# A change to a kernel

A Trainium2 kernel in Tile. Each change is traced through the code before it is run; then its result is given, and at the end why.

## The inputs

From the reference program:

~~~python
D_MODEL = 1024
BATCH = 1
SEQ = 256
DEPTH = 2
HEAD_DIM = 64
N_NSA_HEADS = 8
N_NSA_KV = 2
NSA_GROUP = N_NSA_HEADS // N_NSA_KV
N_FOX_HEADS = 8
MIX_WIDTH = (N_NSA_HEADS + N_FOX_HEADS) * HEAD_DIM
N_BRANCH = 3
CMP_LEN = 32
CMP_STRIDE = 16
CMP_HIDDEN = 256
SEL_BLOCK = 64
SEL_TOPK = 16
WINDOW = 512
Q_BLOCK = 128
SEL_Q_BLOCK = 32
ROPE_THETA = 500000.0
ROPE_DIMS = HEAD_DIM // 4
D_FF = 4 * D_MODEL
NORM_EPS = 1e-6
NEG_INF = -1e30
FORCED_SCORE = 1e4
NSA_Q_COLS = N_NSA_HEADS * HEAD_DIM
KV_COLS = N_NSA_KV * HEAD_DIM
NSA_GATE_COLS = N_NSA_HEADS * N_BRANCH
FOX_COLS = N_FOX_HEADS * HEAD_DIM
FOX_F_COLS = N_FOX_HEADS
COL_SIZES = (NSA_Q_COLS, KV_COLS, KV_COLS, KV_COLS, KV_COLS, KV_COLS, KV_COLS, NSA_GATE_COLS, FOX_COLS, FOX_COLS, FOX_COLS, FOX_F_COLS)
IN_COLS = NSA_Q_COLS + 6 * KV_COLS + NSA_GATE_COLS + 3 * FOX_COLS + FOX_F_COLS
kernel_name = "nsa_fox_hymba_sandwich_trunk"
_drawn_inputs = setup_inputs
def setup_inputs(seed: int = 0) -> dict:
    key = jax.random.key(seed)
    ks = jax.random.split(key, 22)
    f32 = jnp.float32
    nrm = lambda k, shape, fan_in: jax.random.normal(k, shape, f32) * (fan_in ** -0.5)
    small = lambda k, shape, sc: sc * jax.random.normal(k, shape, f32)
    gain = lambda k: 1.0 + 0.05 * jax.random.normal(k, (DEPTH, D_MODEL), f32)
    cmp_in = CMP_LEN * HEAD_DIM
    return {
        "x": jax.random.normal(ks[0], (BATCH, SEQ, D_MODEL), f32),
        "w_in": nrm(ks[1], (DEPTH, D_MODEL, IN_COLS), D_MODEL),
        "b_nsa_gate": small(ks[2], (DEPTH, NSA_GATE_COLS), 0.01),
        "b_forget": jax.random.uniform(ks[3], (DEPTH, N_FOX_HEADS), f32, minval=1.0, maxval=6.0),
        "cmp_pos_k": small(ks[4], (DEPTH, CMP_LEN, HEAD_DIM), 0.1),
        "cmp_w1_k": nrm(ks[5], (DEPTH, cmp_in, CMP_HIDDEN), cmp_in),
        "cmp_b1_k": small(ks[6], (DEPTH, CMP_HIDDEN), 0.01),
        "cmp_w2_k": nrm(ks[7], (DEPTH, CMP_HIDDEN, HEAD_DIM), CMP_HIDDEN),
        "cmp_b2_k": small(ks[8], (DEPTH, HEAD_DIM), 0.01),
        "cmp_pos_v": small(ks[9], (DEPTH, CMP_LEN, HEAD_DIM), 0.1),
        "cmp_w1_v": nrm(ks[10], (DEPTH, cmp_in, CMP_HIDDEN), cmp_in),
        "cmp_b1_v": small(ks[11], (DEPTH, CMP_HIDDEN), 0.01),
        "cmp_w2_v": nrm(ks[12], (DEPTH, CMP_HIDDEN, HEAD_DIM), CMP_HIDDEN),
        "cmp_b2_v": small(ks[13], (DEPTH, HEAD_DIM), 0.01),
        "w_out": nrm(ks[14], (DEPTH, MIX_WIDTH, D_MODEL), MIX_WIDTH),
        "w_up": nrm(ks[15], (DEPTH, D_MODEL, D_FF), D_MODEL),
        "w_down": nrm(ks[16], (DEPTH, D_FF, D_MODEL), D_FF),
        "g_pre_mix": gain(ks[17]),
        "g_post_mix": gain(ks[18]),
        "g_pre_mlp": gain(ks[19]),
        "g_post_mlp": gain(ks[20]),
    }
def setup_inputs(seed=0):
    import zlib
    import numpy as np
    out = dict(_drawn_inputs(seed))
    spreads = {}
    factors = {'b_nsa_gate': 26.762,
     'cmp_pos_k': 6.475,
     'cmp_b1_k': 64.0,
     'cmp_b2_k': 64.0,
     'cmp_b1_v': 8.0,
     'cmp_b2_v': 5.165}
    for name, (base, spread) in spreads.items():
        noise = np.random.default_rng([zlib.crc32(name.encode()), seed]).standard_normal(out[name].shape)
        drawn = base * np.exp(spread * noise) if base else spread * noise
        out[name] = __import__('jax').numpy.asarray(drawn.astype(out[name].dtype))
    for name, factor in factors.items():
        out[name] = (out[name] * factor).astype(out[name].dtype)
    return out
~~~

## The kernel

This version passes the check below.

~~~python
from contextlib import ExitStack
import numpy as np
import concourse.bass as bass
import concourse.tile as tile
from concourse import mybir
F32 = mybir.dt.float32
F32R = mybir.dt.float32r
AF = mybir.ActivationFunctionType
OP = mybir.AluOpType
PSUM = bass.MemoryType.PSUM
P = 128
D = 1024
S = 256
NT = 2
DEPTH = 2
HD = 64
FF = 4096
NIN = 2848
NEG = -1e30
PRIO = 400
EPS = 1e-6
SEGS = ((0, 128, 0), (128, 384, 1))
GELU_C = 1.5957691216057308
C_ID, C_ROPE, C_SID, C_TRI, C_MASK, C_CM, C_M01, C_ROW, C_SEL, C_END = np.cumsum(
    [0, 128, 64, 32, 256, 256, 32, 32, 8, 8]).tolist()
def constants():
    c = np.zeros((P, C_END), np.float32)
    i = np.arange(P)
    c[:, C_ID:C_ID + P] = np.eye(P)
    causal = np.where(i[None, :] <= i[:, None], 0.0, NEG)
    c[:, C_MASK + 128:C_MASK + 256] = causal
    c[:, C_TRI:C_TRI + 128] = i[:, None] <= i[None, :]
    c[:, C_TRI + 128:C_TRI + 256] = 1.0
    inv = np.float32(500000.0) ** (-np.arange(8, dtype=np.float32) * np.float32(2.0) / np.float32(16.0))
    for t in range(NT):
        ang = (i + t * P).astype(np.float32)[:, None] * inv[None, :].astype(np.float32)
        o = C_ROPE + 32 * t
        c[:, o:o + 8] = c[:, o + 8:o + 16] = np.cos(ang)
        c[:, o + 16:o + 24] = -np.sin(ang)
        c[:, o + 24:o + 32] = np.sin(ang)
        ok = (16 * np.arange(16) + 31)[None, :] <= (i + t * P)[:, None]
        c[:, C_CM + 16 * t:C_CM + 16 * t + 16] = np.where(ok, 0.0, NEG)
        c[:, C_M01 + 16 * t:C_M01 + 16 * t + 16] = ok
    for h in range(8):
        c[16 * h:16 * h + 16, C_ROW + h] = 1.0
        c[h, C_SEL + h] = c[64 + h, C_SEL + h] = 1.0
    for m in range(32):
        c[m::32, C_SID + m] = 1.0
    return c
class Weights:
    LOADS, SPLITS = 7, 2
    def __init__(self, nc, pool, units):
        self.nc, self.pool, self.units = nc, pool, units
        self.raw, self.done = {}, {}
        self.loaded = self.cut = 0
    def load(self, upto):
        while self.loaded <= min(upto, len(self.units) - 1):
            i = self.loaded
            self.loaded += 1
            kind, shape, src = self.units[i]
            raw = self.pool.tile([P] + shape, F32, name="wraw", tag="raw", bufs=self.LOADS - self.SPLITS)
            self.nc.sync.dma_start(raw, src)
            self.raw[i] = raw
    def split(self, upto):
        while self.cut <= min(upto, len(self.units) - 1):
            i = self.cut
            self.cut += 1
            kind, shape, src = self.units[i]
            raw = self.raw.pop(i)
            if kind == "raw":
                self.done[i] = raw
                continue
            hi = self.pool.tile([P] + shape, F32R, name="whi", tag="whi", bufs=6)
            lo = self.pool.tile([P] + shape, F32R, name="wlo", tag="wlo", bufs=6)
            self.nc.scalar.activation(hi, raw, AF.Copy)
            self.nc.vector.tensor_sub(lo, raw, hi.bitcast(F32))
            self.done[i] = (hi, lo)
    def get(self, i):
        self.load(i + self.SPLITS)
        self.split(i + self.SPLITS)
        self.load(i + self.LOADS)
        return self.done.pop(i)
def body(tc, A, consts_in, out):
    with ExitStack() as ctx:
        sb = ctx.enter_context(tc.tile_pool(name="sb", bufs=1))
        wp = ctx.enter_context(tc.tile_pool(name="wp", bufs=1))
        pp = ctx.enter_context(tc.tile_pool(name="pp", bufs=1, space=PSUM))
        trunk(tc, A, consts_in, out, sb, wp, pp)
def trunk(tc, A, consts_in, out, sb, wp, pp):
    nc = tc.nc
    def psum(tag):
        return pp.tile([P, 512], F32, name=tag, tag=tag, bufs={"acc": 4, "s": 3, "o": 1}[tag])
    def small(shape, name, bufs=2):
        return sb.tile(shape, F32, name=name, tag=name, bufs=bufs)
    units, index = [], {}
    def add_unit(key, shape, src, kind="split"):
        index[key] = len(units)
        units.append((kind, shape, src))
    PARTS = [(0, 2), (2, 4), (4, 6), (6, 8)]
    FIRST = [(0, 1), (1, 2), (2, 4), (4, 6), (6, 8)]
    parts_of = lambda l, c: FIRST if (l, c) == (0, 0) else PARTS
    CHUNKS = [(512, 1024), (1024, 1312), (0, 512), (1312, 1824), (1824, 2336), (2336, 2848)]
    RIDES = {}
    seq = [(1, 2), (1, 3), (2, 0), (2, 1), (2, 2), (2, 3), (3, 0), (3, 1)]
    for j, cq in enumerate(seq):
        RIDES[cq] = ("kv"[j // 4], j % 4)
    for l in range(DEPTH):
        w_in = A["w_in"][l].rearrange("(k p) n -> p k n", p=P)
        for c, (a, b) in enumerate(CHUNKS):
            for q, (k0, k1) in enumerate(parts_of(l, c)):
                add_unit((l, "in", c, q), [k1 - k0, b - a], w_in[:, k0:k1, a:b])
                if (c, q) in RIDES:
                    s, j = RIDES[c, q]
                    w1 = A["cmp_w1_" + s][l].rearrange("(k p) n -> p k n", p=P)
                    add_unit((l, "w1" + s, j), [4, 256], w1[:, 4 * j:4 * j + 4, :], "raw")
        wo = A["w_out"][l].rearrange("(k p) n -> p k n", p=P)
        for k in range(8):
            add_unit((l, "out", k), [1, D], wo[:, k:k + 1, :])
        wu = A["w_up"][l].rearrange("(k p) n -> p k n", p=P)
        wd = A["w_down"][l].rearrange("(k p) n -> p k n", p=P)
        def up_units(fc):
            for q in range(4):
                add_unit((l, "up", fc, q), [2, 512],
                         wu[:, 2 * q:2 * q + 2, fc * 512:fc * 512 + 512])
        up_units(0)
        for fc in range(8):
            if fc < 7:
                up_units(fc + 1)
            for q in range(4):
                add_unit((l, "dn", fc, q), [1, D], wd[:, 4 * fc + q:4 * fc + q + 1, :])
    W = Weights(nc, wp, units)
    def weight(*key):
        return W.get(index[key])
    nc.scalar.preload_act_table_set("natural_log_exp_and_others")
    X = [sb.tile([P, D], F32, name=f"x{t}") for t in range(NT)]
    cst = sb.tile([P, C_END], F32, name="cst")
    ident = cst[:, C_ID:C_ID + P]
    xin = A["x"][0].rearrange("(t p) d -> t p d", p=P)
    grow = sb.tile([P, D], F32, name="grow", tag="gain", bufs=2)[0:1, :]
    nc.sync.dma_start(grow, A["g_pre_mix"][0:1, :])
    nc.sync.dma_start(cst[:, :P], consts_in[:, :P])
    for n in range(2):
        nc.sync.dma_start(X[0][:, n * 512:n * 512 + 512], xin[0][:, n * 512:n * 512 + 512])
    W.load(1)
    nc.sync.dma_start(X[1], xin[1])
    W.load(3)
    nc.sync.dma_start(cst[:, P:C_TRI], consts_in[:, P:C_TRI])
    W.load(4)
    eps_t = small([P, 1], "eps", 1)
    nc.vector.memset(eps_t, EPS)
    one_t = small([P, 1], "one", 1)
    nc.vector.memset(one_t, 1.0)
    ones_row = small([1, P], "ones_row", 1)
    nc.vector.memset(ones_row, 1.0)
    kst = {}
    kbd = sb.tile([P, 2, 2, 16], F32, name="kbd")
    nc.vector.memset(kbd, 0.0)
    for s in "kv":
        kst[s] = sb.tile([P, 16, 2, 16], F32, name="kst" + s)
        nc.vector.memset(kst[s][:, 8:, :, 15:16], 0.0)
    lf = [sb.tile([P, 72], F32, name=f"lf{t}") for t in range(NT)]
    for t in range(NT):
        nc.vector.memset(lf[t], 0.0)
    def load_gain(name, l):
        g = sb.tile([P, D], F32, name=name, tag="gain", bufs=2)
        nc.sync.dma_start(g, A[name][l].partition_broadcast(P))
        return g
    def load_params(l):
        rows = small([37, P], "rows", 1)
        nc.sync.dma_start(rows, A["rows"][l])
        bias = small([P, 96], "bias")
        nc.sync.dma_start(bias, A["bias"][l].partition_broadcast(P))
        w2t = small([P, 2, 2, 2, HD], "w2", 1)
        nc.sync.dma_start(w2t, A["w2"][l])
        return rows, bias, {"k": w2t[:, 0], "v": w2t[:, 1]}
    tokt = lambda name: sb.tile([P, 512], F32, name=name, tag="tok", bufs=4)
    def mm3(ps, a, b, start, stop, check=True):
        for j, (u, v) in enumerate(((0, 0), (0, 1), (1, 0))):
            nc.tensor.matmul(ps, a[u], b[v], start=start and j == 0, stop=stop and j == 2,
                             skip_group_check=not check)
    def split(src, dst):
        nc.scalar.activation(dst[0], src, AF.Copy)
        nc.vector.tensor_sub(dst[1], src, dst[0].bitcast(F32))
    def rsqrt_into(v, tag):
        y = small([P, 1], tag + "y", 4)
        nc.scalar.activation(y, v, AF.Ln, bias=eps_t)
        nc.scalar.activation(y, y, AF.Exp, scale=-0.5)
        t = small([P, 1], tag + "t", 4)
        nc.vector.tensor_scalar(t, v, EPS, -0.5, op0=OP.add, op1=OP.mult)
        nc.vector.scalar_tensor_tensor(t, y, t, y, op0=OP.mult, op1=OP.mult)
        r = small([P, 1], tag + "r", 4)
        nc.vector.scalar_tensor_tensor(r, t, 1.5, y, op0=OP.add, op1=OP.mult)
        return r
    def rstd_of_x(t, tag):
        junk = small([P, 512], "rl").bitcast(mybir.dt.bfloat16)
        ssq = small([P, 1], tag + "s")
        nc.scalar.activation(junk, X[t], AF.Square, scale=1.0 / 32.0, accum_out=ssq)
        return rsqrt_into(ssq, tag)
    def new_xT():
        return [sb.tile([P, 8, S], F32R, name=f"xT{j}", tag=f"xT{j}", bufs=1) for j in range(2)]
    half = lambda n: slice(n * 512, n * 512 + 512)
    def to_xT(t, n, xg, xT):
        ps = psum("s")
        for k in range(4):
            nc.tensor.transpose(ps[:, k * P:k * P + P], xg[:, k * P:k * P + P], ident)
        split(ps.rearrange("p (k n) -> p k n", k=4), [y[:, 4 * n:4 * n + 4, t * P:t * P + P] for y in xT])
    def pre_gain(g_post, g_next):
        xo = []
        for t in range(NT):
            xo.append(sb.tile([P, D], F32, name="xo", tag="xo", bufs=2))
            nc.vector.tensor_mul(xo[t], X[t], g_next)
        nc.vector.tensor_mul(g_next, g_next, g_post)
        return g_next, xo
    def sandwich(t, acc, g_post, pre=None, xT=None, r4=None, r2=None, store=None):
        sq = small([P, 2], "sq")
        m = small([P, D], "pm", 1)
        mg = small([P, D], "pmg", 1) if pre else None
        for n in range(2):
            junk = small([P, 512], "rl")
            nc.scalar.activation(junk, acc[n], AF.Square, scale=1.0 / 32.0, accum_out=sq[:, n:n + 1])
            if pre:
                nc.vector.tensor_mul(mg[:, half(n)], acc[n], pre[0][:, half(n)])
            else:
                nc.vector.tensor_mul(m[:, half(n)], acc[n], g_post[:, half(n)])
        v = small([P, 1], "ss")
        if r4 is None:
            nc.vector.tensor_add(v, sq[:, 0:1], sq[:, 1:2])
        else:
            nc.vector.tensor_scalar(v, sq[:, 0:1], sq[:, 1:2], r4, op0=OP.add, op1=OP.mult)
        r = rsqrt_into(v, "pn")
        if r2 is not None:
            rr = small([P, 1], "pnrr", 4)
            nc.vector.tensor_mul(rr, r, r2)
            r = rr
        if pre:
            xg = []
            for n in range(2):
                xg.append(tokt("xg"))
                for c in (0, 256):
                    a = n * 512 + c
                    nc.vector.scalar_tensor_tensor(xg[n][:, c:c + 256], mg[:, a:a + 256], r, pre[1][t][:, a:a + 256],
                                                   op0=OP.mult, op1=OP.add)
            yield
            for n in range(2):
                to_xT(t, n, xg[n], xT)
            yield
            for n in range(2):
                nc.vector.tensor_mul(m[:, half(n)], acc[n], g_post[:, half(n)])
        for n in range(2):
            nc.vector.scalar_tensor_tensor(X[t][:, half(n)], m[:, half(n)], r, X[t][:, half(n)],
                                           op0=OP.mult, op1=OP.add)
            if store is not None:
                nc.sync.dma_start(store[:, half(n)], X[t][:, half(n)])
        yield
    def rope(dst, src, t, nh):
        o = C_ROPE + 32 * t
        cc = cst[:, None, o:o + 16].to_broadcast([P, nh, 16])
        ns = cst[:, None, o + 16:o + 24].to_broadcast([P, nh, 8])
        sn = cst[:, None, o + 24:o + 32].to_broadcast([P, nh, 8])
        t1 = small([P, 8, 16], "rope1")[:, :nh, :]
        t2 = small([P, 8, 16], "rope2")[:, :nh, :]
        nc.vector.tensor_mul(t1[:, :, 0:8], src[:, :, 8:16], ns)
        nc.vector.tensor_mul(t1[:, :, 8:16], src[:, :, 0:8], sn)
        nc.vector.tensor_mul(t2, src[:, :, 0:16], cc)
        nc.vector.tensor_add(dst[:, :, 0:16], t2, t1)
    qT_tile = lambda name: sb.tile([P, 4, S], F32, name=name, tag="qT", bufs=3)
    heads = lambda x: x.rearrange("p (h d) -> p h d", d=HD)
    gps = [psum("acc") for n in range(2)]
    for n in range(2):
        nc.tensor.matmul(gps[n], ones_row, grow[:, half(n)], start=True, stop=True)
    xT = new_xT()
    for n in range(2):
        xg = tokt("xg")
        nc.vector.tensor_mul(xg, X[0][:, half(n)], gps[n])
        to_xT(0, n, xg, xT)
    selr = sb.tile([P, 8], F32R, name="selr")
    r_mix = [None, None]
    carry = None
    for l in range(DEPTH):
        first = l == 0
        if first:
            params = load_params(0)
            nc.sync.dma_start(cst[:, C_TRI:], consts_in[:, C_TRI:])
        rows, bias, w2 = params
        smT = small([P, 37], "smT", 1)
        posT = {"k": smT[:, 0:16], "v": smT[:, 16:32]}
        b1T = smT[:, 32:36]
        b2k = smT[:, 36:37]
        kv_tok, kS, kW, q_tok, q_rot = ([None] * 2 for _ in range(5))
        vS, vW, fV, gate = ([None] * 2 for _ in range(4))
        T = {}
        oT = {}
        accs = {}
        def dup(dst, src, r):
            nc.scalar.activation(dst.rearrange("p (h j d) -> p h j d", j=2, d=HD),
                                 heads(src)[:, :, None, :].to_broadcast([P, src.shape[1] // HD, 2, HD]),
                                 AF.Copy, scale=r)
        def evac0(t, ps):
            r = r_mix[t]
            kv_tok[t] = tokt("kv_tok")
            dup(kv_tok[t], ps[:, 0:256], r)
            kS[t] = small([P, 256], "kS")
            dup(kS[t], ps[:, 256:384], r)
            vS[t] = small([P, 128], "vS")
            nc.vector.tensor_scalar(vS[t], ps[:, 384:512], r, None, op0=OP.mult)
            rope(heads(kS[t]), heads(kS[t]), t, 4)
        def evac1(t, ps):
            r = r_mix[t]
            kW[t] = small([P, 256], "kW")
            dup(kW[t], ps[:, 0:128], r)
            z = small([P, 32], "z")
            nc.vector.scalar_tensor_tensor(z, ps[:, 256:288], r, bias[:, 0:32], op0=OP.mult, op1=OP.add)
            vW[t] = small([P, 128], "vW")
            nc.vector.tensor_scalar(vW[t], ps[:, 128:256], r, None, op0=OP.mult)
            zf = z[:, 24:32]
            a = small([P, 8], "absz")
            nc.vector.scalar_tensor_tensor(a, zf, -1.0, zf, op0=OP.mult, op1=OP.max)
            gate[t] = small([P, 24], "gate")
            nc.scalar.activation(gate[t], z[:, 0:24], AF.Exp, scale=-1.0)
            nc.scalar.activation(a, a, AF.Exp, scale=-1.0)
            nc.scalar.activation(a, a, AF.Ln, bias=one_t)
            m = small([P, 8], "minz")
            nc.vector.tensor_scalar(m, zf, 0.0, -8.0, op0=OP.min, op1=OP.mult)
            rope(heads(kW[t]), heads(kW[t]), t, 4)
            nc.vector.tensor_scalar(gate[t], gate[t], 1.0, None, op0=OP.add)
            nc.vector.reciprocal(gate[t], gate[t])
            for o in (0, 64):
                nc.vector.scalar_tensor_tensor(lf[t][:, o:o + 8], a, 8.0, m, op0=OP.mult, op1=OP.add)
        def evac2(t, ps):
            q_tok[t], q_rot[t] = tokt("q_tok"), tokt("q_rot")
            nc.scalar.activation(q_tok[t], ps, AF.Copy, scale=r_mix[t])
            nc.vector.tensor_scalar(q_rot[t], ps, r_mix[t], None, op0=OP.mult)
            rope(heads(q_rot[t]), heads(q_tok[t]), t, 8)
        def evac_tok(name):
            def f(t, ps):
                if name == "fV":
                    fV[t] = sb.tile([P, 512], F32, name="fV", tag="fV", bufs=2)
                    nc.scalar.activation(fV[t], ps, AF.Copy, scale=r_mix[t])
                else:
                    T[name, t] = tokt(name)
                    if t:
                        nc.scalar.activation(T[name, t], ps, AF.Copy, scale=r_mix[t])
                    else:
                        nc.vector.tensor_scalar(T[name, t], ps, r_mix[t], None, op0=OP.mult)
            return f
        def transpose_into(dst, src, t, eng):
            ps = psum("s")
            for j in range(4):
                nc.tensor.transpose(ps[:, j * P:j * P + P], src[:, j * P:j * P + P], ident)
            o = dst[:, :, t * P:t * P + P]
            i = ps.rearrange("p (j n) -> p j n", j=4)
            if eng:
                nc.scalar.activation(o, i, AF.Copy)
            else:
                nc.vector.tensor_copy(o, i)
        def k_transpose(src):
            ps = psum("s")
            for g in range(2):
                for t in range(NT):
                    nc.tensor.transpose(ps[:, g * S + t * P:g * S + t * P + P], src[t][:, g * P:g * P + P], ident)
            kT = small([P, 2, S], "kT")
            nc.scalar.activation(kT, ps.rearrange("p (g n) -> p g n", g=2), AF.Copy)
            return kT
        def gather_blocks(si):
            s = "kv"[si]
            ps = psum("s")
            for g in range(2):
                for t in range(NT):
                    nc.tensor.transpose(ps[:, g * S + t * P:g * S + t * P + P],
                                        kv_tok[t][:, (2 * si + g) * P:(2 * si + g) * P + P], ident)
            for g in range(2):
                src = ps[:, g * S:g * S + S].rearrange("p (c i j) -> p i c j", c=16, j=2)
                for j in range(2):
                    h = slice(j * HD, j * HD + HD)
                    nc.vector.tensor_add(kst[s][h, 0:8, g, :], src[h, :, :, j],
                                         posT[s][h, 0:8, None].to_broadcast([HD, 8, 16]))
                    nc.vector.tensor_add(kst[s][h, 8:16, g, 0:15], src[h, :, 1:16, j],
                                         posT[s][h, 8:16, None].to_broadcast([HD, 8, 15]))
        def hidden_part(s, q):
            if q == 0:
                T["hid"] = psum("o")
            w1 = weight(l, "w1" + s, q)
            for c in range(4):
                i = 4 * q + c
                nc.tensor.matmul(T["hid"][32 * c:32 * c + 32, :256],
                                 kst[s][:, i, :, :].rearrange("p g n -> p (g n)"), w1[:, c, :],
                                 start=q == 0, stop=q == 3, tile_position=(0, 32 * c))
            if q == 3:
                T["hs" + s] = small([P, 256], "hs")
                nc.vector.tensor_copy(T["hs" + s], T["hid"][:, :256])
        def hidden_T(s):
            si = "kv".index(s)
            pT = psum("s")
            for c in range(2):
                nc.tensor.matmul(pT[:, c * 32:c * 32 + 32], T["hs" + s][:, c * P:c * P + P],
                                 cst[:, C_SID:C_SID + 32], start=True, stop=True)
            u = small([P, 2, 32], "gu")
            nc.vector.tensor_add(u, pT[:, :64].rearrange("p (c n) -> p c n", c=2),
                                 b1T[:, 2 * si:2 * si + 2, None].to_broadcast([P, 2, 32]))
            z = small([P, 2, 32], "gz")
            nc.vector.tensor_mul(z, u, u)
            nc.vector.tensor_scalar(z, z, 0.044715, 1.0, op0=OP.mult, op1=OP.add)
            nc.vector.tensor_mul(z, z, u)
            nc.scalar.activation(z, z, AF.Exp, scale=-GELU_C)
            T["gu" + s], T["gz" + s] = u, z
        def hidden_gelu(s):
            u, z = T["gu" + s], T["gz" + s]
            nc.vector.tensor_scalar(z, z, 1.0, None, op0=OP.add)
            nc.vector.reciprocal(z, z)
            h = small([P, 2, 32], "gh")
            nc.vector.tensor_mul(h, u, z)
            T["gh" + s] = h
            if s == "v":
                hv = small([P, 2, 2, 4, 16], "hv", 1)
                for c in range(2):
                    nc.vector.tensor_copy(hv[:, c], h[:, c].rearrange("p (g n) -> p g n", g=2)[
                        :, :, None, :].to_broadcast([P, 2, 4, 16]))
                T["hv"] = hv
        def compressed_k():
            ps = psum("s")
            for c in range(2):
                nc.tensor.matmul(ps[:, 0:32], w2["k"][:, c].rearrange("p j d -> p (j d)"), T["ghk"][:, c, :],
                                 start=c == 0, stop=c == 1)
            for j in range(2):
                hh = slice(j * HD, j * HD + HD)
                nc.vector.tensor_scalar(kbd[hh, :, j, :], ps[hh, 0:32].rearrange("p (g n) -> p g n", g=2),
                                        b2k[hh], None, op0=OP.add)
        def compressed_v():
            ps = psum("s")
            for c in range(2):
                nc.tensor.matmul(ps[:, 0:128], T["hv"][:, c].rearrange("p g r n -> p (g r n)"),
                                 w2["v"][:, c].rearrange("p j d -> p (j d)"), start=c == 0, stop=c == 1)
            vf = small([P, 2, HD], "vf", 1)
            nc.vector.tensor_add(vf, ps[:, 0:128].rearrange("p (j d) -> p j d", j=2),
                                 bias[:, None, 32:96].to_broadcast([P, 2, HD]))
            vbig = small([P, 4, 2, HD], "vbig", 1)
            for p in range(4):
                nc.vector.tensor_mul(vbig[:, p], vf, cst[:, C_ROW + 2 * p:C_ROW + 2 * p + 2, None].to_broadcast(
                    [P, 2, HD]))
            T["vbig"] = vbig
        b8 = lambda x: x.to_broadcast([P, 8, 16])
        def compressed_scores(t):
            ps = psum("s")
            for p in range(4):
                nc.tensor.matmul(ps[:, p * 32:p * 32 + 32], T["qT"][:, p, t * P:t * P + P],
                                 kbd[:, p // 2].rearrange("p j n -> p (j n)"), start=True, stop=True)
            s = small([P, 8, 16], "cs")
            nc.vector.tensor_add(s, ps[:, :128].rearrange("p (h n) -> p h n", h=8),
                                 b8(cst[:, None, C_CM + 16 * t:C_CM + 16 * t + 16]))
            mx = small([P, 8], "cmx")
            nc.vector.tensor_reduce(mx, s, axis=mybir.AxisListType.X, op=OP.max)
            nc.vector.tensor_sub(s, s, b8(mx[:, :, None]))
            nc.scalar.activation(s, s, AF.Exp, scale=0.125)
            T["cs", t] = s
        def compressed_scale(t):
            s = T["cs", t]
            sm = small([P, 8], "csm")
            nc.vector.tensor_reduce(sm, s, axis=mybir.AxisListType.X, op=OP.add)
            nc.vector.reciprocal(sm, sm)
            nc.vector.tensor_mul(sm, sm, gate[t].rearrange("p (h b) -> p h b", b=3)[:, :, 0])
            nc.vector.tensor_mul(s, s, b8(cst[:, None, C_M01 + 16 * t:C_M01 + 16 * t + 16]))
            nc.vector.tensor_mul(s, s, b8(sm[:, :, None]))
        def compressed_T():
            ps2 = psum("s")
            for t in range(NT):
                nc.tensor.transpose(ps2[:, t * P:t * P + P], T["cs", t].rearrange("p h n -> p (h n)"), ident)
            T["pcT"] = small([P, S], "pcT", 1)
            nc.scalar.activation(T["pcT"], ps2[:, :S], AF.Copy)
        def forget_sums():
            ps = psum("s")
            nc.tensor.matmul(ps[:72, :S], lf[0], cst[:, C_TRI:C_TRI + S], start=True, stop=False)
            nc.tensor.matmul(ps[:72, P:S], lf[1], cst[:, C_TRI:C_TRI + P], start=False, stop=True)
            cum = sb.tile([72, S], F32R, name="cum", tag="cum", bufs=1)
            nc.scalar.activation(cum, ps[:72, :S], AF.Copy)
            nc.vector.tensor_sub(cum[64:72], ps[64:72, :S], cum[64:72].bitcast(F32))
            T["cum"] = cum
        def in_chunk(c, evac, by_token=False):
            n = CHUNKS[c][1] - CHUNKS[c][0]
            parts = parts_of(l, c)
            ps = [None, None]
            ws = {}
            def piece(t, k, hi, lo, k0):
                if k == 0:
                    ps[t] = psum("acc")
                mm3(ps[t][:, :n], [y[:, k, t * P:t * P + P] for y in xT], (hi[:, k - k0, :], lo[:, k - k0, :]),
                    k == 0, k == 7)
            if by_token:
                for t in range(NT):
                    for q, (k0, k1) in enumerate(parts):
                        if t == 0:
                            ws[q] = weight(l, "in", c, q)
                        for k in range(k0, k1):
                            piece(t, k, *ws[q], k0)
                            yield
                    evac(t, ps[t])
                    yield
                return
            for q, (k0, k1) in enumerate(parts):
                w = weight(l, "in", c, q)
                for k in range(k0, k1):
                    for t in range(NT):
                        piece(t, k, *w, k0)
                        yield
                if (c, q) in RIDES:
                    hidden_part(*RIDES[c, q])
                    yield
            for t in range(NT):
                evac(t, ps[t])
            yield
        def out_k(k, ts=(0, 1), w=None):
            hi, lo = w or weight(l, "out", k)
            kind = "nsa" if k < 4 else "fox"
            for t in ts:
                for n in range(2):
                    if k == 0:
                        accs[t, n] = psum("acc")
                    mm3(accs[t, n], [oT[kind, j][:, k % 4, t * P:t * P + P] for j in range(2)],
                        (hi[:, 0, half(n)], lo[:, 0, half(n)]), k == 0, k == 7)
                    yield
        done = set()
        def stream():
            def part(name, gen):
                yield from gen
                done.add(name)
            yield from part("c1", in_chunk(1, evac1))
            yield from part("c2", in_chunk(2, evac2))
            yield from part("c3", in_chunk(3, evac_tok("fq")))
            yield from part("c4", in_chunk(4, evac_tok("fk")))
            yield from part("c5", in_chunk(5, evac_tok("fV")))
            for k in range(5):
                while ("o", k) not in done:
                    yield "wait"
                yield from part(("out", k), out_k(k))
        st_gen = stream()
        def fill(n):
            for _ in range(n):
                if next(st_gen, "end") in ("wait", "end"):
                    return
        def fill_to(name):
            while name not in done:
                assert next(st_gen, "end") not in ("wait", "end")
        def scores(e):
            kind, pair, par, (qT, kT, g, br, V, cols) = e[:4]
            h = slice(par * HD, par * HD + HD)
            ps = psum("s")
            for o, n, q0 in ((0, 128, 0), (128, 256, 128)):
                d = ps[:, o:o + n]
                nc.tensor.matmul(d, T[qT][h, pair, q0:q0 + P], T[kT][h, g, 0:n], start=True, stop=kind == "nsa")
                if kind == "fox":
                    i = 2 * pair + par
                    nc.tensor.matmul(d, selr[:72, i:i + 1].to_broadcast([72, P]), T["cum"][:, 0:n],
                                     start=False, stop=True)
            p = small([P, 384], "pr", 3)
            st = small([P, 4], "st", 4)
            for a, b, t in SEGS:
                nc.vector.tensor_tensor_reduce(
                    out=p[:, a:b], in0=ps[:, a:b], in1=cst[:, C_MASK + 256 - (b - a):C_MASK + 256], op0=OP.add, op1=OP.min,
                    scale=-0.125, scalar=3.0e38, accum_out=st[:, t:t + 1])
            for a, b, t in SEGS:
                nc.scalar.activation(p[:, a:b], p[:, a:b], AF.Exp, scale=-1.0, bias=st[:, t:t + 1],
                                     accum_out=st[:, 2 + t:3 + t])
            return p, st
        def scale(e, p, st):
            kind, pair, par, (qT, kT, g, br, V, cols) = e[:4]
            nc.vector.reciprocal(st[:, 2:4], st[:, 2:4])
            for a, b, t in SEGS:
                if br is None:
                    nc.vector.tensor_scalar(p[:, a:b], p[:, a:b], st[:, 2 + t:3 + t], None, op0=OP.mult)
                else:
                    c = 3 * (2 * pair + par) + br
                    nc.vector.tensor_scalar(p[:, a:b], p[:, a:b], st[:, 2 + t:3 + t], gate[t][:, c:c + 1],
                                            op0=OP.mult, op1=OP.mult)
        def probs_T(p, eng):
            ps = psum("s")
            for a in (0, 128, 256):
                nc.tensor.transpose(ps[:, a:a + P], p[:, a:a + P], ident)
            pT = small([P, 384], "prT", 3)
            if eng:
                nc.scalar.activation(pT, ps[:, :384], AF.Copy)
            else:
                nc.vector.tensor_copy(pT, ps[:, :384])
            return pT
        def pv(o, pTs, V, cols, first, last):
            for kb in range(2):
                for par in range(2):
                    h = slice(par * HD, par * HD + HD)
                    c = cols[par]
                    if kb == 0:
                        nc.tensor.matmul(o[h, 0:S], V[0][:, c:c + HD], pTs[par][:, 0:S],
                                         start=first, stop=False, skip_group_check=True)
                    else:
                        nc.tensor.matmul(o[h, P:S], V[1][:, c:c + HD], pTs[par][:, S:S + P],
                                         start=False, stop=last, skip_group_check=True)
        def o_evac(o, kind, pair):
            if (kind, 0) not in oT:
                for j in range(2):
                    oT[kind, j] = sb.tile([P, 4, S], F32R, name="oT", tag=f"act{j}", bufs=2)
            split(o[:, :S], [oT[kind, j][:, pair, :] for j in range(2)])
            done.add(("o", pair + (0 if kind == "nsa" else 4)))
        if first:
            for m in range(2):
                xg = tokt("xg")
                nc.vector.tensor_mul(xg, X[1][:, half(m)], gps[m])
                to_xT(1, m, xg, xT)
            for t in range(NT):
                r_mix[t] = rstd_of_x(t, "rm")
        if first:
            for _ in in_chunk(0, evac0):
                pass
        else:
            with tc.manual_schedule(engines={mybir.EngineType.PE}):
                for n, _ in enumerate(in_chunk(0, evac0, by_token=True)):
                    if n == 6:
                        urgent(carry[1])
                        for t in range(NT):
                            next(carry[t])
                            r_mix[t] = rstd_of_x(t, "rm")
        ps = psum("s")
        nc.tensor.transpose(ps[:, :37], rows, ident[:37, :37])
        nc.vector.tensor_copy(smT, ps[:, :37])
        if first:
            nc.scalar.activation(selr, cst[:, C_SEL:C_SEL + 8], AF.Copy)
        fill(2)
        gather_blocks(0)
        fill(3)
        gather_blocks(1)
        fill(2)
        T["kS"] = k_transpose(kS)
        fill_to("c1")
        fill(3)
        T["kW"] = k_transpose(kW)
        forget_sums()
        fill_to("c2")
        g_post = load_gain("g_post_mix", l)
        g_pre2 = load_gain("g_pre_mlp", l)
        T["qT"], T["qR"] = qT_tile("qT"), qT_tile("qrT")
        fill(2)
        hidden_T("k")
        fill(1)
        for t in range(NT):
            transpose_into(T["qR"], q_rot[t], t, 1)
        fill(1)
        hidden_gelu("k")
        for t in range(NT):
            transpose_into(T["qT"], q_tok[t], t, t)
        fill(1)
        compressed_k()
        nsa_subs = lambda p: [("qR", "kS", p // 2, 1, vS, [(p // 2) * HD] * 2),
                              ("qR", "kW", p // 2, 2, vW, [(p // 2) * HD] * 2)]
        fox_subs = lambda p: [("fqT", "fkT", p, None, fV, [2 * p * HD, 2 * p * HD + HD])]
        flat = []
        for kind, subs in (("nsa", nsa_subs), ("fox", fox_subs)):
            for pair in range(4):
                ss = subs(pair)
                for si, sub in enumerate(ss):
                    for par in range(2):
                        flat.append((kind, pair, par, sub, si == 0, si == len(ss) - 1))
        def fox_T(which):
            T[which + "T"] = qT_tile(which + "T")
            for t in range(NT):
                transpose_into(T[which + "T"], T[which, t], t, t)
        side = {0: lambda: compressed_scores(0), 1: lambda: (compressed_scale(0), compressed_scores(1)),
                2: lambda: compressed_scale(1), 3: compressed_T,
                4: lambda: (fill_to("c3"), hidden_T("v")), 5: lambda: hidden_gelu("v"),
                6: compressed_v, 7: lambda: fox_T("fq"),
                15: lambda: (fill_to("c4"), fox_T("fk")), 17: lambda: fill_to("c5")}
        SIDE_FILL = 1
        st = {}
        o = None
        for i in range(len(flat) + 4):
            if 0 <= i - 1 < len(flat):
                scale(flat[i - 1], *st[i - 1])
            if i < len(flat):
                st[i] = scores(flat[i])
            fill(1 if i < 16 else 1)
            if i in side:
                side[i]()
                fill(1)
            if 0 <= i - 2 < len(flat):
                p = st[i - 2][0]
                st[i - 2] = probs_T(p, i % 2)
            fill(1)
            j = i - 3
            if 0 <= j < len(flat) and flat[j][2] == 1:
                kind, pair, par, sub, first_sub, last_sub = flat[j]
                if first_sub:
                    o = psum("o")
                extra = last_sub and kind == "nsa"
                pv(o, [st.pop(j - 1), st.pop(j)], sub[4], sub[5], first_sub, last_sub and not extra)
                if extra:
                    nc.tensor.matmul(o[:, :S], T["vbig"][:, pair].rearrange("p j d -> p (j d)"), T["pcT"],
                                     start=False, stop=True, skip_group_check=True)
                if last_sub:
                    o_evac(o, kind, pair)
            if i >= 12 or i % 2:
                fill(1)
        for k in range(5):
            fill_to(("out", k))
        pre = pre_gain(g_post, g_pre2)
        wl = [weight(l, "out", k) for k in (5, 6, 7)]
        xT = new_xT()
        def out_last(t, n):
            for k in (5, 6, 7):
                hi, lo = wl[k - 5]
                mm3(accs[t, n], [oT["fox", j][:, k % 4, t * P:t * P + P] for j in range(2)],
                    (hi[:, 0, half(n)], lo[:, 0, half(n)]), False, k == 7)
        def urgent(gen):
            with tc.high_priority(offset=PRIO):
                next(gen)
        pe_order = ExitStack()
        pe_order.enter_context(tc.manual_schedule(engines={mybir.EngineType.PE}))
        steps = [sandwich(t, [accs[t, 0], accs[t, 1]], g_post, pre, xT) for t in range(NT)]
        out_last(0, 0)
        out_last(0, 1)
        urgent(steps[0])
        out_last(1, 0)
        urgent(steps[0])
        out_last(1, 1)
        urgent(steps[1])
        g_post2 = load_gain("g_post_mlp", l)
        last_l = l == DEPTH - 1
        if not last_l:
            gpre = load_gain("g_pre_mix", l + 1)
            params = load_params(l + 1)
        r2s, r4s = [], []
        def row_factors():
            for t in range(NT):
                r = rstd_of_x(t, "rp")
                for tag, rs in (("r2", r2s), ("r4", r4s)):
                    x = small([P, 1], tag, 4)
                    nc.vector.tensor_mul(x, r, r)
                    rs.append(x)
                    r = x
        def up(fc, then=None):
            a = [sb.tile([P, 4, S], F32R, name="aT", tag=f"act{j}", bufs=2) for j in range(2)]
            ps = [psum("s") for _ in range(2)]
            for q in range(4):
                w = weight(l, "up", fc, q)
                for k in (2 * q, 2 * q + 1):
                    for b in range(4):
                        d = ps[b // 2][:, (b % 2) * S:(b % 2) * S + S]
                        mm3(d, [y[:, k % 2, b * P:b * P + P] for y in w], [y[:, k, :] for y in xT],
                            k == 0 and b % 2 == 0, k == 7, check=False)
                if then is not None and q == 1:
                    then()
            for b2 in range(2):
                rl = small([P, 512], "rl")
                nc.scalar.activation(rl, ps[b2], AF.Relu)
                h2 = tokt("h2")
                nc.vector.scalar_tensor_tensor(h2, ps[b2], 0.0, rl, op0=OP.max, op1=OP.mult)
                d = [y[:, 2 * b2:2 * b2 + 2, :].rearrange("p b n -> p (b n)") for y in a]
                nc.scalar.activation(d[0], rl, AF.Square)
                nc.vector.tensor_sub(d[1], h2, d[0].bitcast(F32))
            return a
        def up0():
            a = [sb.tile([P, 4, S], F32R, name="aT", tag=f"act{j}", bufs=2) for j in range(2)]
            ws = [None] * 4
            h2 = [None, None]
            def products(t, ps, k0, k1):
                for k in range(k0, k1):
                    if ws[k // 2] is None:
                        ws[k // 2] = weight(l, "up", 0, k // 2)
                    w = ws[k // 2]
                    mm3(ps, [y[:, k, t * P:t * P + P] for y in xT], [y[:, k % 2, :] for y in w], k == 0, k == 7)
            def square(t, ps):
                rl = small([P, 512], "rl")
                nc.scalar.activation(rl, ps, AF.Relu)
                h2[t] = tokt("h2")
                nc.vector.scalar_tensor_tensor(h2[t], ps, 0.0, rl, op0=OP.max, op1=OP.mult)
            def turn(t):
                ps = psum("s")
                for b in range(4):
                    nc.tensor.transpose(ps[:, b * P:b * P + P], h2[t][:, b * P:b * P + P], ident)
                split(ps.rearrange("p (b n) -> p b n", b=4), [y[:, :, t * P:t * P + P] for y in a])
            ps0 = psum("s")
            products(0, ps0, 0, 7)
            urgent(steps[1])
            products(0, ps0, 7, 8)
            square(0, ps0)
            next(steps[0])
            next(steps[1])
            ps1 = psum("s")
            products(1, ps1, 0, 4)
            turn(0)
            products(1, ps1, 4, 8)
            square(1, ps1)
            return a, lambda: turn(1)
        ys = {}
        act, then = up0()
        for fc in range(8):
            if fc < 7:
                nxt = up(fc + 1, then)
                then = None
            if fc == 0:
                row_factors()
            def down(t, n, k, w):
                if fc == 0 and k == 0:
                    ys[t, n] = psum("acc")
                mm3(ys[t, n], [act[j][:, k, t * P:t * P + P] for j in range(2)],
                    (w[0][:, 0, half(n)], w[1][:, 0, half(n)]), fc == 0 and k == 0, fc == 7 and k == 3)
            if fc < 7:
                for k in range(4):
                    w = weight(l, "dn", fc, k)
                    for t in range(NT):
                        for n in range(2):
                            down(t, n, k, w)
                act = nxt
                continue
            pre = None
            if not last_l:
                xT = new_xT()
                pre = pre_gain(g_post2, gpre)
            ws = [None] * 4
            steps = [sandwich(t, [ys[t, 0], ys[t, 1]], g_post2, pre, xT, r4s[t], r2s[t],
                              out[0].rearrange("(t p) d -> t p d", p=P)[t] if last_l else None) for t in range(NT)]
            for t in range(NT):
                for n in range(2):
                    for k in range(4):
                        if ws[k] is None:
                            ws[k] = weight(l, "dn", fc, k)
                        down(t, n, k, ws[k])
                    if t == 1 and n == 0 and not last_l:
                        urgent(steps[0])
                urgent(steps[t])
            pe_order.close()
            carry = None if last_l else steps
_BIG = ["x", "w_in", "cmp_w1_k", "cmp_w1_v", "w_out", "w_up", "w_down",
        "g_pre_mix", "g_post_mix", "g_pre_mlp", "g_post_mlp"]
def layouts(a):
    r = {k: np.ascontiguousarray(a[k]) for k in _BIG}
    w = r["w_in"]
    r["w_in"] = np.concatenate([w[:, :, :1304], w[:, :, 2840:], w[:, :, 1304:2840]], axis=2)
    r["rows"] = np.concatenate([a["cmp_pos_k"].reshape(DEPTH, 16, P), a["cmp_pos_v"].reshape(DEPTH, 16, P),
                                a["cmp_b1_k"].reshape(DEPTH, 2, P), a["cmp_b1_v"].reshape(DEPTH, 2, P),
                                np.concatenate([a["cmp_b2_k"]] * 2, axis=1).reshape(DEPTH, 1, P)], axis=1)
    r["bias"] = np.concatenate([a["b_nsa_gate"], a["b_forget"], a["cmp_b2_v"]], axis=1)
    w2 = [a[k].reshape(DEPTH, 2, P, 1, HD).transpose(0, 2, 1, 3, 4) for k in ("cmp_w2_k", "cmp_w2_v")]
    r["w2"] = np.stack([np.concatenate([x, x], axis=3) for x in w2], axis=2)
    r["consts"] = constants()
    return {k: np.ascontiguousarray(v) for k, v in r.items()}
def kernel(**inputs):
    import concourse.bacc as bacc
    from concourse.bass_utils import run_bass_kernel_spmd
    nc = bacc.Bacc("TRN2", target_bir_lowering=False, num_devices=1)
    arrays, aps = {}, {}
    for name, a in layouts({k: np.asarray(v) for k, v in inputs.items()}).items():
        arrays[f"in_{name}_dram"] = a
        aps[name] = nc.dram_tensor(f"in_{name}_dram", a.shape, F32, kind="ExternalInput").ap()
    out = nc.dram_tensor("out_0_dram", (1, S, D), F32, kind="ExternalOutput").ap()
    with tile.TileContext(nc) as tc:
        body(tc, aps, aps["consts"], out)
    r = run_bass_kernel_spmd(nc, [arrays], core_ids=[0])
    return r.results[0]["out_0_dram"]
~~~

## The check

Each version is built for the chip and then run in the instruction-level simulator with its race detector on. The run must end, and the outputs must be finite and agree with the reference within bounds. A version can fail by a data race, a semaphore race, a deadlock, NaN or inf, wrong values, a read of memory that it has not written, or a refusal by the build. The simulator fills memory that was never written with NaN and refuses most reads of bytes that still belong to an earlier tile. Tile gives a tile its slot at its first write; tiles of one tag take their slots in the order in which the code first writes them, while other ready work may be reordered; a deadlock over slots is found when the kernel is built.

## Change 1, to the kernel above

~~~diff
--- before.py
+++ after.py
@@ -18,6 +18,7 @@
 NIN = 2848
 NEG = -1e30
 PRIO = 400
+ORDERED = {mybir.EngineType.PE, mybir.EngineType.DVE, mybir.EngineType.Activation}
 EPS = 1e-6
 SEGS = ((0, 128, 0), (128, 384, 1))
 GELU_C = 1.5957691216057308
@@ -608,12 +609,12 @@
             for _ in in_chunk(0, evac0):
                 pass
         else:
-            with tc.manual_schedule(engines={mybir.EngineType.PE}):
+            with tc.manual_schedule(engines=ORDERED):
                 for n, _ in enumerate(in_chunk(0, evac0, by_token=True)):
                     if n == 6:
-                        urgent(carry[1])
+                        urgent(carry)
+                        next(carry)
                         for t in range(NT):
-                            next(carry[t])
                             r_mix[t] = rstd_of_x(t, "rm")
         ps = psum("s")
         nc.tensor.transpose(ps[:, :37], rows, ident[:37, :37])
@@ -708,7 +709,7 @@
             with tc.high_priority(offset=PRIO):
                 next(gen)
         pe_order = ExitStack()
-        pe_order.enter_context(tc.manual_schedule(engines={mybir.EngineType.PE}))
+        pe_order.enter_context(tc.manual_schedule(engines=ORDERED))
         steps = [sandwich(t, [accs[t, 0], accs[t, 1]], g_post, pre, xT) for t in range(NT)]
         out_last(0, 0)
         out_last(0, 1)
@@ -823,7 +824,9 @@
                         urgent(steps[0])
                 urgent(steps[t])
             pe_order.close()
-            carry = None if last_l else steps
+            if not last_l:
+                next(steps[0])
+                carry = steps[1]
 _BIG = ["x", "w_in", "cmp_w1_k", "cmp_w1_v", "w_out", "w_up", "w_down",
         "g_pre_mix", "g_post_mix", "g_pre_mlp", "g_post_mlp"]
 def layouts(a):
~~~

### Trace

1. Hunks in order.
   - `ORDERED`: a set naming PE, DVE and Activation.
   - Layer-1 chunk 0: `manual_schedule(engines=ORDERED)`. At `n == 6` it runs `urgent(carry)`, `next(carry)`, then `rstd_of_x` for both t. This touches xT, PSUM "s" and "acc", tag "pm" and X.
   - `pe_order` uses `ORDERED`, covering `out_last`, `up0`, `up`, `down` and sandwich work.
   - End of layer 0: after `pe_order.close()`, `next(steps[0])` runs and `carry = steps[1]`. This touches "pm", `ys[0,*]` and X[0].
   - No shape, tag or buffer count changes.

2. Names. `mybir` is imported above `ORDERED`, and `mybir.EngineType.PE` was already in use. The Trainium skill's overview gives PE, ACT and DVE as engine names, and its DMA page writes the pair as `{SP, Activation}`. `urgent` is read in layer 1 before its redefinition, but layer 0 bound it in the same function. With `last_l` true `carry` stays old, and nothing reads it afterwards.

3. Are the generators at the right yield? With `pre`, `sandwich` yields after xg, after `to_xT`, and after the X update.
   - Layer 0, fc 7: `urgent(steps[0])` after t=0 gives yield 1. The call at `t == 1 and n == 0` gives yield 2. `urgent(steps[1])` after t=1 gives its yield 1.
   - The new `next(steps[0])` runs the third part of t=0: `m` from `acc[n]`, then X[0].
   - Layer 1, n=6: `urgent(carry)` is `to_xT(1, ...)` and `next(carry)` is the X[1] update. No part is skipped or run twice, and no StopIteration arises.

4. Does data still precede its use? `rstd_of_x(0)` reads X[0] after the update now traced at the end of layer 0. `rstd_of_x(1)` follows `next(carry)`. `pre_gain` made `xo` from the old X before either update. `by_token` pieces for t=0 read columns 0:128 of xT, written by `to_xT(0)`. The t=1 pieces begin at n=9, after `to_xT(1)` at n=6. `evac0(0, ...)` runs after k=7, so `r_mix[0]` is set. The arithmetic is the same as before.

5. The main question is a cycle: with three engines in code order, does any tile's first write wait on a reader that the code places later on an ordered engine? "acc" has 4 slots and the four `ys` tiles fill them. In layer 1 the first matmul of `ps[0]` needs one. Formerly the last reader of `ys[0,n]` was traced at n=6, behind that matmul, and only a freely scheduled DVE could run it early. Now `nc.vector.tensor_mul(m[:, half(n)], acc[n], ...)` of t=0 is traced before the region. It frees `ys[0,0]` and `ys[0,1]` for `ps[0]` (n=0) and `ps[1]` (n=9). The `ys[1,*]` readers come at n=6. The moved line closes this cycle.

6. "acc" in the long region: `accs` tiles are read last in the third parts, `next(steps[0])` and `next(steps[1])` inside `up0`. `ys` first writes come in `down` at fc 0, later in the code. In order.

7. "whi"/"wlo", 6 slots. `get(i)` splits up to i+2, whose slot predecessor is i-4.
   - fc 7: `dn 3` splits layer 1's c0 q1 and needs dn6 q3, whose matmuls are earlier. Held then: dn7 0..3, q0, q1, exactly 6.
   - Layer 1: `get(q0)` splits q2 and needs dn7 0, last used at t=1, n=1 of fc 7. `get(q3)` splits c1 q1 and needs dn7 3. Held: q0..q3, c1 q0, c1 q1, again 6.
   - `up0`: q0 to q3 need out 4 to out 7, all used by `out_last(1,1)`. `up(1)` q0 needs up0 q0, last used in `products(1, ps1, 0, 4)`.
   Each predecessor's matmul precedes the split. An ACT or DVE queue head waiting there waits only for earlier PE work.

8. "raw" loads stay on `nc.sync`, which is not in `ORDERED`. Unit i+7 waits for the split of i+2 in the same `get`, already traced. The first "raw" kind ride is consumed in chunk 1, outside both regions.

9. "s", 3 slots. In `up0`, `ps0` stays open through 7 k's while `to_xT(1)` takes two more. Their splits precede `square(0)` in ACT and DVE order, and none needs `ps0`. `ps1` then takes a freed slot, and `turn(0)` another. In `up(1)` the two `ps` plus `turn(1)` make 3. `square(1)` and `split` of `turn(0)` were traced earlier. No later reader is involved.

10. "tok", 4 slots. Mix sandwich: four xg; `h2[0]` and `h2[1]` need t=0's xg, transposed by `to_xT(0)`. The two h2 of `up(1)` need t=1's xg, transposed inside `up0`. The two of `up(2)` need `h2[0]` and `h2[1]`, turned by then. At fc 7, four xg again, then `kv_tok[0]` needs t=0's first xg, already read. All forward.

11. Single slots. "pm": `m` of t=0 is first written in its third part and t=1's in the next, in both sandwiches, so the early `small` call takes nothing. "pmg": t=0's reads end in part one, before t=1 writes. "xo": each pair is read in part one, before the next `pre_gain`. xT: old readers (chunk 5, or `up(7)`) precede `to_xT(0)`. "act0/1" with 2: `up(2)` writes after `down` of fc 0.

12. "gain", 2 slots, is the one place traced backwards: the `gpre` load precedes the last reads of `g_post` in `up0`. Does it block? It is a DMA on the unordered sync queue, and no DVE operation before those reads uses `gpre`; its first use is `pre_gain` at fc 7. The `gpre` load merely starts late. `g_post2` replaces `g_pre2`, whose part-one reads were traced before it.

13. The work between the regions (`next(steps[0])`) lies outside manual order. It needs only `ys[0,*]`, `r` and the "pm" slot from the mix sandwich. "pnr" has 4 slots for four values per layer, and the next `pnr` writes come in layer 1's mix, after both uses. It is free to run, so PE's wait for "acc" ends.

14. Same-engine and PSUM hazards. VectorE strict FIFO does not itself make a read-after-write safe, as the Trainium skill's VectorE page says. Here Tile derives waits from accesses, and the change adds no hand-made semaphore. In this change reordering alone removes no dependency edge.

15. Weighing. No fault was found in data, generator state or space. The riskiest access is layer 1's first write to `ps[0]` under DVE order, closed by the moved `next(steps[0])`. The remaining risk is how the builder treats three ordered engines together with `high_priority`, which the printed lines do not show. A pass is expected, with deadlock as the alternative.

Verdict before the run: it passes the check (chance of passing: 85 in 100).

### Result

The version passed the check.

## Why change 1 passed

A near version deadlocked:

~~~text
DeadlockException: Deadlock detected!
Tile acc_3511 (needed by I-3512, InstMatmult from kernel.py::180) is waiting for a slot of tag 'acc' (without tag= or offset=, a tile's tag is its name) of pool 'pp' (bufs=4); all of that tag's slots are held by acc_2036, acc_2040, acc_2044, acc_2048.
Tile whi_3651 (needed by I-3653, InstActivation from kernel.py::76) is waiting for a slot of tag 'whi' (without tag= or offset=, a tile's tag is its name) of pool 'wp' (bufs=6); all of that tag's slots are held by whi_3379, whi_3388, whi_3505, whi_3518, whi_3530, whi_3542.
[cut]
~~~

From that version to this one:

~~~diff
--- before.py
+++ after.py
@@ -613,7 +613,7 @@
                 for n, _ in enumerate(in_chunk(0, evac0, by_token=True)):
                     if n == 6:
-                        urgent(carry[1])
+                        urgent(carry)
+                        next(carry)
                         for t in range(NT):
-                            next(carry[t])
                             r_mix[t] = rstd_of_x(t, "rm")
         ps = psum("s")
@@ -825,5 +825,7 @@
                 urgent(steps[t])
             pe_order.close()
-            carry = None if last_l else steps
+            if not last_l:
+                next(steps[0])
+                carry = steps[1]
 _BIG = ["x", "w_in", "cmp_w1_k", "cmp_w1_v", "w_out", "w_up", "w_down",
         "g_pre_mix", "g_post_mix", "g_pre_mlp", "g_post_mlp"]
~~~

The easiest place to break was layer 1's first `ps[0]` matmul. It needs one of 4 "acc" slots, and the four `ys` tiles still hold all of them.

In the near version, the last readers of `ys[0,*]`, the `tensor_mul(m[:, half(n)], acc[n], ...)` of t=0, came at `n == 6` through `next(carry[t])`, behind `urgent(carry[1])`. That `urgent` runs `to_xT(1, ...)`, whose `split` puts a `tensor_sub` on DVE that needs PE transposes. With PE and DVE both in code order, those transposes stand behind the stuck matmul and the `tensor_mul` stands behind the `tensor_sub`: a ring.

The message fits: acc_3511 (an InstMatmult) waits while acc_2036, acc_2040, acc_2044 and acc_2048 hold the tag. The whi_3651 wait is likely downstream, since six split weights are held until PE moves. The message names waiters and holders only; the DVE link is read from the code.

This version runs `next(steps[0])` after `pe_order.close()` and before layer 1's region, so t=0's readers no longer stand behind PE work of that region and two "acc" slots come free. t=1's part can stay at `n == 6`, because `ps[0]` and `ps[1]` need only two slots.

The deciding point, a full tag's slots still held while their last readers wait under ordered engines, comes from the code and the message.

On a chip. No chip run of this version is shown, and a pass in the simulator leaves that open.

The trace in hindsight. Step 5 decided it: four `ys` tiles fill "acc", and the moved `next(steps[0])` frees two slots before `ps[0]`. The near version's message confirms the four holders. Step 5 left the middle link unstated: the DVE `tensor_sub` of `to_xT(1)` waits for PE transposes behind the stuck matmul. Step 7's six weights held match the message's six `whi` holders. Recounted: `by_token` yields put t=1's first piece at n=9; "whi" predecessors sit at i-4; "raw" at i+2; "pnr" gives four values per layer. Step 13 is wrong in detail, without effect on the outcome: in the MLP sandwich the third part's `r` is the `pnrr` tile (`r = rr`), two per layer in 4 slots, and that part also reads `g_post2` and X[0], so "needs only" is too narrow. Step 11's third part for `m` exists only where `pre` is set; layer 1's last sandwich writes `m` in its only part, t=0 before t=1. Step 15's doubt about `high_priority` beside three ordered engines rested on the unseen builder; the pass settles it for this build only.

To carry over. When a change puts several engines in code order, check for each full tag whose waiting first write is on an ordered engine that the last reader of at least one of the tiles holding its slots is not queued behind an operation that needs work placed after the waiting first write.
